# A change to a kernel

A Trainium2 kernel in raw Bass. Each change is traced through the code before it is run; then its result is given, and at the end why.

## The inputs

From the reference program:

~~~python
D_MODEL = 1024
BATCH = 1
SEQ = 256
DEPTH = 2
HEAD_DIM = 64
N_A_LAYERS = DEPTH // 2
N_B_LAYERS = DEPTH - N_A_LAYERS
DIFF_HEADS = D_MODEL // (2 * HEAD_DIM)
DIL_GROUPS = ((128, 1), (512, 4), (2048, 16))
N_GROUPS = len(DIL_GROUPS)
DIL_HEADS = D_MODEL // HEAD_DIM
D_FF = 4 * D_MODEL
ROPE_THETA = 10000.0
BLOCK = 128
LAM_STD = 0.1
EPS = 1e-6
MEM_LEN = 256
CONV_WIDTH = 256
CONV_K = 3
RET_HEADS = 4
RET_QK_DIM = 64
RET_V_DIM = 128
RET_CHUNK = 128
RET_QK = RET_HEADS * RET_QK_DIM
RET_V = RET_HEADS * RET_V_DIM
ROPE_BASE = 10000.0
SG_GROUPS = 4
SG_GROUP_DIM = 64
SG_WIDTH = SG_GROUPS * SG_GROUP_DIM
SG_CHUNK = 128
N_BRANCH = 3
XA_HEADS = 4
XA_HEAD_DIM = D_MODEL // XA_HEADS
D_FF_2 = -(-8 * D_MODEL // (3 * 256)) * 256
IN_WIDTHS = (CONV_WIDTH, CONV_WIDTH, CONV_WIDTH,
             RET_QK, RET_QK, RET_V, RET_V,
             2 * SG_WIDTH,
             N_BRANCH * D_MODEL)
IN_COLS = int(sum(IN_WIDTHS))
_drawn_inputs = setup_inputs
def setup_inputs(seed=0):
    out = dict(first_inputs(seed))
    for name, value in second_inputs(seed + 1).items():
        if name != "x":
            out[name + "_2"] = value
    return out
def setup_inputs(seed=0):
    import zlib
    import numpy as np
    out = dict(_drawn_inputs(seed))
    spreads = {}
    factors = {'a_k_gain': 3.268,
     'a_lam_q1': 8.0,
     'a_sub_gain': 2.84,
     'kv_norm': 8.0,
     'kv_k_gain': 8.0,
     'b_norm': 8.0,
     'b_q_gain': 8.0,
     'norm_mix_2': 3.604,
     'ret_gn_2': 8.0,
     'sg_ln_2': 8.0,
     'norm_xa_2': 8.0,
     'norm_mem_2': 8.0,
     'norm_ffn_2': 5.353,
     'final_norm_2': 2.854}
    for name, (base, spread) in spreads.items():
        noise = np.random.default_rng([zlib.crc32(name.encode()), seed]).standard_normal(out[name].shape)
        drawn = base * np.exp(spread * noise) if base else spread * noise
        out[name] = __import__('jax').numpy.asarray(drawn.astype(out[name].dtype))
    for name, factor in factors.items():
        out[name] = (out[name] * factor).astype(out[name].dtype)
    return out
~~~

## The kernel

This version passes the check below. Parts that the changes do not touch are left out, as marked.

~~~python
import math
from contextlib import ExitStack
import numpy as np
import concourse.bass as bass
from concourse import mybir
from concourse.alu_op_type import AluOpType as ALU
ACT = mybir.ActivationFunctionType
F32, F32R, BF16, I32 = mybir.dt.float32, mybir.dt.float32r, mybir.dt.bfloat16, mybir.dt.int32
X = mybir.AxisListType.X
P = 128
EPS = 1e-6
RAW, SPLIT = 3, 3
AHEAD = SPLIT - 1
TILE = 2048
# ... lines 15 to 17 left out
LOWEST = -3.0e38
# ... lines 19 to 28 left out
    def mark(self, name, key=None, by=1):
        s = self.sem(name)
        self.count[name] += by
        if key is not None:
            assert key not in self.seen, key
            self.seen[key] = (name, self.count[name])
        return s, by
    def at(self, *key):
        if self.known is None:
            self.asked.add(key)
            return self.sem("unknown"), 1
        name, value = self.known[key]
        return self.sem(name), value
# ... lines 42 to 61 left out
def build(nc, a, a_c, out, known):
    S, D = a["x"].shape[1:]
    T = S // P
    KD = D // P
    FF = a["m_w_up"].shape[2]
    FF2 = a["w1_2"].shape[2]
    L2 = a["w_in_2"].shape[0]
    G3 = a["kv_k_gain"].shape[0]
    ctx = ExitStack()
    with ctx:
        M = Marks(nc, ctx, known)
        mark, at = M.mark, M.at
        def sb(name, shape, dt=F32):
            return ctx.enter_context(nc.sbuf_tensor(name, shape, dt))
        def sb_twice(name, shape):
            with nc.sbuf_tensor(name, shape, F32) as exact:
                pass
            return exact, sb(f"{name}_rounded", shape, F32R)
        raw = sb("raw", [P, RAW, TILE])
        whi = sb("whi", [P, SPLIT, TILE], F32R)
        wlo = sb("wlo", [P, SPLIT, TILE], F32R)
        x = sb("x_res", [P, T, D])
        nat, nat_r = sb_twice("nat", [P, T, D])
        h_both = sb("h_both", [P, KD, 2, S], F32R)
# ... lines 86 to 92 stand in the diff
        gT = sb("gT", [P, 160])
        st = sb("st", [P, 64])
        nw = sb("nw", [P, 4, 16])
        rst = sb("rst", [P, 8])
        rsp = sb("rsp", [P, T])
        msp = sb("msp", [P, 2, T])
        rqk = sb("rqk", [P, 2, T, 8])
        mx = sb("mx", [P, 8])
        power = sb("power", [P, 1])
# ... lines 102 to 113 left out
        ps = ctx.enter_context(nc.psum_tensor("ps", [P, 8, 512], F32))
        ACC, TB, SC, OB = 0, 2, 4, 6
# ... lines 116 to 163 left out
        for half in range(2):
# ... lines 165 to 173 left out
        NG = FF2 // 256
# ... lines 175 to 196 left out
        qkT = [take(4, S) for _ in range(2)]
# ... lines 198 to 222 left out
        mst, dst = take(T, 16), take(T, 16)
# ... lines 224 to 251 left out
        gfin = kmf[:, 0:D]
        fin = vm
# ... lines 254 to 287 left out
        SCALE = 64 ** -0.5
        SEGS = [(0, 128), (128, 384)]
        NA, NU = 2, len(units)
        def prob(i, p, h):
            return prT[h][:, 1, :] if p % 2 else pr[:, h, :]
# ... lines 293 to 317 left out
        def _(sp):
# ... lines 319 to 321 left out
            for m, (kc, cols, srcs) in enumerate(tiles):
# ... lines 323 to 326 left out
                if m < 2:
                    for t in range(T):
                        last = sp.dma_start(x[:, t, m * 512:(m + 1) * 512], a["x"][0, t * P:(t + 1) * P, m * 512:(m + 1) * 512])
                        last.then_inc(*mark(f"x_loaded{m}", ("xload", m) if t == T - 1 else None, 16))
# ... lines 331 to 343 left out
                if m == RAW + 1:
                    sp.wait_ge(*at("masks"))
                    sp.dma_start(memr, a["mem_2"][0].rearrange("(t p) d -> p t d", p=P)).then_inc(
                        *mark("mem_loaded", ("mem",), 16))
                if m == MB + 29:
                    sp.wait_ge(*at("b av", 0, 3))
                    sp.wait_ge(*at("mem turned stored"))
                    sp.dma_start(mem2.rearrange("p k s -> p (k s)"), mem_turned).then_inc(*mark("mem_loaded", ("mem 2",), 16))
            for t in range(T):
                for n in range(2):
                    cols = slice(n * 512, (n + 1) * 512)
                    sp.wait_ge(*at("final", t, n))
                    sp.dma_start(out[0, t * P:(t + 1) * P, cols], fin[:, t, cols]).then_inc(*mark("stored", ("stored", t, n), 16))
            sp.wait_ge(*at("stored", T - 1, 1))
        @block.tensor
        def _(pe):
# ... lines 360 to 377 left out
            def tile(h, k0, banks, start, stop, turned=None, free=None, mid=None, early=None, by_block=False, event="T free"):
                m = c.m
                kc, cols, _ = tiles[m]
                hi, lo = h
                if m not in PARTS:
                    pe.wait_ge(*at("lo", m))
                n = min(512, cols)
                halves = range(cols // n)
                for outer in range(T) if by_block else halves:
                    for inner in halves if by_block else range(T):
# ... lines 388 to 390 left out
                        if by_block and t == half == 1:
                            for part_ in range(2):
# ... lines 393 to 400 left out
                                ins.then_inc(*mark("products", ("acc", m, t, half) if part_ else ("acc first", m)))
                            continue
                        for k in range(kc):
                            if turned is not None and t == half == 0:
                                pe.wait_ge(*at(event if k % 2 else event + " 0", turned + (k0 + k) // 2))
                            if m in PARTS and t == 0 and k % (kc // PARTS[m]) == 0:
                                pe.wait_ge(*at(*part("lo", m, k * PARTS[m] // kc)))
# ... lines 408 to 414 left out
                            if k == kc - 1:
                                ins.then_inc(*mark("products", ("acc", m, t, half)))
# ... lines 417 to 446 left out
            def scores(i, p):
                if p:
                    pe.wait_ge(*at("exp", i, p - 1))
                elif i:
                    pe.wait_ge(*at("exp", i - 1, 3))
                pe.wait_ge(*at("T free", uq[i] + p // 2))
                pe.wait_ge(*at("T free", uk[i] + p // 2))
                for t in range(T):
# ... lines 455 to 465 stand in the diff
                transposes([prob(i, p, 0)[:, j * P:(j + 1) * P] for j in range(3)])
            def av(i, p):
# ... lines 468 to 535 left out
            def b_turn_p(half, i):
                bu[half, i] = turned_at["b p", half, i] = c.tu
                for h in range(2):
                    pe.wait_ge(*(at("b prob", half, i) if h else at("b prob 0", half, i)))
# ... lines 540 to 559 left out
            def b_hook(hook):
                half, step, p, turned = b_steps(hook)
# ... lines 562 to 569 left out
            def up_chunk(turned=None, early=None, slot=None, n=0, mid=None, h=hT[0]):
                ch = c.ch
                hi, lo = h
                for k0 in (0, 4):
                    m = c.m
                    pe.wait_ge(*at("lo", m))
                    for nb in range(4):
                        if k0 == 0 and nb % 2 == 0:
                            pe.wait_ge(*at("acc free", ch - 1, nb // 2))
                        for k in range(4):
                            if turned is not None and nb == 0:
                                pe.wait_ge(*at("T free" if k % 2 else "T free 0", turned + (k0 + k) // 2))
                            w = k * 512 + nb * P
                            acc = ps[:, ACC + nb // 2, (nb % 2) * S:(nb % 2 + 1) * S]
                            wh, wl = whi[:, m % SPLIT, w:w + P], wlo[:, m % SPLIT, w:w + P]
                            xh, xl = hi[:, k0 + k, :], lo[:, k0 + k, :]
                            pe.matmul(acc, wh, xh, start=k0 == k == nb % 2 == 0, stop=False)
                            pe.matmul(acc, wh, xl, start=False, stop=False)
                            ins = pe.matmul(acc, wl, xh, start=False, stop=k0 == 4 and k == 3 and nb % 2 == 1)
                        if nb % 2:
                            ins.then_inc(*mark("products", ("acc", m, nb // 2, 0)))
                        if early is not None and k0 == 0 and nb == 1:
                            early()
                        if mid is not None and nb == 1:
                            mid(n + k0 // 4)
                    c.m += 1
                    if k0 == 4:
                        c.ch += 1
                    if slot is not None:
                        slot(n + k0 // 4)
            def up_apart(banks, turned=None, early=None, second=False):
                ch = c.ch
# ... lines 602 to 625 stand in the diff
                G = FF // 512
                up_apart(UP_FIRST, tx[v], lambda: x_half(v, 1))
                for j in range(1, G + 1):
                    if j < G:
                        up_apart(UP_LATER, second=j == 1)
                    for i in range(2):
                        last = j == G and i == 1
                        pe.wait_ge(*at("up lo", v, j - 1, i))
                        tile(hT[1], 4 * ((j - 1) % 2) + 2 * i, DN, j == 1 and i == 0, last, None, None,
                             (lambda: x_half(v + 1, 0)) if last else None)
# ... lines 636 to 716 left out
            for l in range(L2):
# ... lines 718 to 816 left out
                def xa_values(h):
                    pe.wait_ge(*at("T free", up_[h]))
                    if h >= 2:
                        pe.wait_ge(*at("xo lo", l, h - 2))
# ... lines 821 to 850 left out
                for h in range(2):
                    pe.wait_ge(*at("xo lo", l, h))
# ... lines 853 to 858 left out
                for h in (2, 3):
                    pe.wait_ge(*at("xo lo", l, h))
# ... lines 861 to 868 left out
                ins.then_inc(*mark("row_turned", ("r turned", l)))
                for j in range(1, NG + 1):
                    if j < NG:
                        up_apart(UP_LATER, second=j == 1)
                    pe.wait_ge(*at("ff lo", l, j - 1))
# ... lines 874 to 878 left out
        def _(act):
            c = Walk()
            sc = nc.scalar
            CP = ACT.Copy
            def split(m):
# ... lines 884 to 886 left out
                if m >= SPLIT:
                    act.wait_ge(*at("acc", m - SPLIT, T - 1, tiles[m - SPLIT][1] // 1024))
                sc.activation(whi[:, m % SPLIT, :], raw[:, m % RAW, :], CP).then_inc(*mark("hi_ready", ("hi", m)))
            def split_part(m, j):
                act.wait_ge(*at(*part_landed(m, j)))
                cols = part_of(m, j)
                sc.activation(whi[:, m, cols], raw[:, m, cols], CP).then_inc(*mark("hi_ready", part("hi", m, j)))
            def tick():
                split(c.m + AHEAD)
                c.m += 1
            def hi_of(dst, gain=None, n=512, by_place=False):
# ... lines 898 to 900 left out
                if gain is None:
                    ins = sc.activation(dst, b, CP)
                else:
                    for j in range(2):
                        d, s = dst[:, j, :], b[:, j, :]
# ... lines 906 to 911 stand in the diff
                for g in range(nk // 2):
                    d = dst[0][:, first + 2 * g:first + 2 * g + 2, :]
                    hi_of(d, None if gain is None else (lambda j: gain(2 * g + j)), 512, by_place)
# ... lines 915 to 917 left out
            def kv_hi(n):
                for k in range(4 * n, 4 * n + 4):
                    u = turned_at["b x"] + k // 2
                    act.wait_ge(*at("b in", u))
                    ins = sc.activation(by_position(hT[1][0][:, k, :]), by_token(ps[:, bank_of(u), k % 2 * S:(k % 2 + 1) * S]), CP,
                                        scale=gcol("kv", k))
                    if k % 2:
                        ins.then_inc(*mark("hi_turned", ("kv hi", u)))
            def plain(dst, n=512):
# ... lines 927 to 931 left out
                sc.activation(dst, b, CP).then_inc(*mark("turned_a", ("T free", u)))
# ... lines 933 to 943 left out
            def begin(v, junk):
                tick()
                x_half(v, 1)
                stats(v, junk)
                if v == 2:
                    kv_hi(0)
            def out_of_acc(fn, dst, rs=None, n=512, ts=range(T)):
                ch, m = c.ch, c.m - 1
                if rs is not None:
                    act.wait_ge(*at(*rs[1]))
                for t in ts:
                    act.wait_ge(*at("acc", m, t, 0))
                    scale = 1.0 if rs is None else rs[0][:, t:t + 1]
                    ins = sc.activation(dst(t), ps[:, ACC + t, 0:n], fn, scale=scale)
# ... lines 958 to 962 left out
            def exps(i, p):
                act.wait_ge(*at("negmax", i, p))
                for t in range(T):
# ... lines 966 to 972 stand in the diff
                act.wait_ge(*at("b negmax", half, i))
                if i >= 2 or half:
                    act.wait_ge(*at("T", turned_at["b p", half, i - 2] + 1 if i >= 2 else turned_at["b p", 0, 6 + i] + 1))
                for h in range(2):
                    ins = sc.activation(b_pr[i % 2][:, h, :], ps[:, SC + 2 * (i % 2) + h, :], ACT.Exp,
                                        bias=b_neg[:, i % 2, h:h + 1], accum_out=b_den[:, i % 2, h:h + 1])
                ins.then_inc(*mark("exps", ("b exp", half, i)))
            def b_out(half, p):
# ... lines 981 to 983 left out
                if half:
                    sc.activation(by_token(hT[1][0][:, 4 + p, :]), src, CP).then_inc(*mark("hi_turned", ("T hi", u)))
                else:
                    sc.activation(by_token(b_o[:, p, :]), src, CP).then_inc(*mark("turned_a", ("T free", u)))
            def b_hook(hook):
                half, step, p, turned = b_steps(hook)
# ... lines 990 to 1004 left out
                if hook in B_MEM_TURNS:
# ... lines 1006 to 1008 left out
                    for k in range(4 * B_MEM_TURNS[hook], 4 * B_MEM_TURNS[hook] + 4):
                        sc.activation(hT[0][0][:, k, :], mem2[:, k, :], CP, scale=gcol("mem1", k)).then_inc(
                            *mark("memory_hi", ("mem 2 hi", k)))
            def b_products(n):
# ... lines 1013 to 1028 left out
                elif n < B_PRODUCTS + 4:
# ... lines 1030 to 1032 left out
                    for b in range(2):
                        act.wait_ge(*at("acc", MB + n, b, 0))
                        sc.activation(k2s[k][:, b, :], ps[:, ACC + b, :], CP).then_inc(*mark("acc_out_a", ("acc free", c.ch, b)))
# ... lines 1036 to 1051 left out
            def mlp(v, l):
                G = FF // 512
                for j in range(G + 1):
                    if j < G:
# ... lines 1056 to 1061 left out
                        for b in range(2):
# ... lines 1063 to 1066 left out
                            sc.activation(up_c[:, b, :].rearrange("p (k s) -> p k s", k=2), ps[:, first:first + 2, S:2 * S], CP).then_inc(
                                *mark("low_products", ("up low", v, j, b)))
                        c.ch += 1
                        for b in range(2):
                            act.wait_ge(*at("up", v, j, b))
                            k = 4 * (j % 2) + 2 * b
                            sc.activation(hT[1][0][:, k:k + 2, :].rearrange("p k s -> p (k s)"), up_q[:, b, :], CP).then_inc(
# ... lines 1074 to 1076 left out
                        tick()
                x_half(v + 1, 0)
# ... lines 1079 to 1085 stand in the diff
            turn(2, hT[0], lambda k: gcol("a_norm", 2 + k), 2)
            for j in range(1, PARTS[0]):
# ... lines 1088 to 1092 left out
            def heads_turned(s, i):
                c.tu = turned_at["qk"[s], i]
                for g in range(2):
                    plain(qkT[s][:, 2 * g:2 * g + 2, :].rearrange("p k s -> p (k s)"))
            def a_turned(n):
# ... lines 1098 to 1104 left out
                if n in MEM_TURNS:
                    half = MEM_TURNS[n]
                    c.tu = turned_at["mem", half]
                    for k in range(4 * half, 4 * half + 4, 2):
                        u = c.tu
                        hi_of(hT[1][0][:, k:k + 2, :], lambda j: gcol("mem0", k + j))
                        sc.activation(mem_t[:, k:k + 2, :].rearrange("p k s -> p (k s)"), ps[:, bank_of(u), :], CP).then_inc(
# ... lines 1112 to 1116 left out
            def a_products(n):
# ... lines 1118 to 1137 left out
                elif n < A_UNITS + 4:
                    k = 4 * ((n - A_UNITS) // 2)
                    for b in range(2):
                        act.wait_ge(*at("acc", n, b, 0))
                        sc.activation(kms[:, k + 2 * b:k + 2 * b + 2, :].rearrange("p k s -> p (k s)"), ps[:, ACC + b, :], CP).then_inc(
# ... lines 1143 to 1145 left out
                else:
                    k = (n - A_UNITS - 4) // 2
                    if k == 0:
                        act.wait_ge(*at("mem turned stored"))
                    out_of_acc(CP, lambda tt: vms[:, tt, 512 * k:512 * k + 512])
                    same[("mem values", 0, k)] = ("acc free", c.ch - 1, 1)
            def a_squares(i):
# ... lines 1153 to 1155 left out
                for t in range(T):
                    act.wait_ge(*at("av", i, 3))
                    if i == 0:
                        sc.activation(nat[:, t, 0:512], ps[:, OB + t, :], CP).then_inc(*mark("heads_out", ("o out", 0, t)))
# ... lines 1160 to 1164 left out
            for n in range(A_OUT):
# ... lines 1166 to 1177 left out
                if n == 0:
                    act.wait_ge(*at("constants 2"))
                    sc.activation(maskb[:], wide[:, 0:384 + 2 * 512], CP).then_inc(
# ... lines 1181 to 1183 left out
                if n == 5:
                    act.wait_ge(*at("lam dots"))
                    sc.activation(lamt[:, 2:4], lamt[:, 0:2], ACT.Exp).then_inc(*mark("lam_exps", ("lam exps",)))
# ... lines 1187 to 1205 left out
            for n in range(B_OUT):
# ... lines 1207 to 1216 left out
                if n == B_PRODUCTS + 1:
# ... lines 1218 to 1220 left out
                    sc.activation(hT[1][0][:, 0:4, :].rearrange("p k s -> p (k s)"), b_o.rearrange("p k s -> p (k s)"), CP).then_inc(
# ... lines 1222 to 1227 left out
            junk2 = pnf[:, 4608:5632]
            for l in range(L2):
# ... lines 1230 to 1258 left out
                for gi in range(6):
# ... lines 1260 to 1273 left out
                    if gi == 2:
                        for t in range(T):
                            act.wait_ge(*at("ret av", l, 1))
                            sc.activation(on[:, t, :], ps[:, OB + t, :], CP).then_inc(
# ... lines 1278 to 1286 left out
                def memory_hi(to, loaded, name):
# ... lines 1288 to 1290 left out
                    sc.activation(to, loaded, CP).then_inc(*mark("memory_hi", (name, l)))
# ... lines 1292 to 1300 left out
                def xq_hi(h):
                    act.wait_ge(*at("acc", c.m - 1, h % 2, 0))
                    sc.activation(q_hi[:, 2 * h:2 * h + 2, :].rearrange("p k s -> p (k s)"), ps[:, ACC + h % 2, :], CP).then_inc(
# ... lines 1304 to 1318 left out
                def xo_hi(h):
                    act.wait_ge(*at("xav", l, h))
                    sc.activation(hT[1][0][:, 2 * h:2 * h + 2, :].rearrange("p k s -> p (k s)"), ps[:, OB + h % 2, :], CP).then_inc(
# ... lines 1322 to 1347 left out
                c.ch += 1
                c.tu = turned_at["xa end", l] - 2
# ... lines 1350 to 1359 stand in the diff
                            act.wait_ge(*at("acc", m, b, 0))
                            if j:
                                act.wait_ge(*at("acc free", c.ch - 1, b))
                            first = (UP_LATER if j else UP_FIRST)[2 * b]
                            sc.activation(f_low[b], ps[:, first:first + 2, S:2 * S], CP).then_inc(*mark("low_products", ("ff low", l, j, b)))
                        ff_low(0)
                        if j == 0:
                            ff_low(1)
                            act.wait_ge(*at("r turned", l))
                            sc.activation(r_row, ps[:, SC, 0:S], CP).then_inc(*mark("row_scales_turned", ("r row", l)))
                        act.wait_ge(*at("ff scaled", l, j))
# ... lines 1371 to 1376 stand in the diff
                        c.ch += 1
                    if j:
                        tick()
                x_half(v + 3, 0)
            v = VMIX[L2 - 1] + 3
            for t in range(T):
                for n in range(2):
# ... lines 1384 to 1388 left out
                    sc.activation(junk2[:, 0:512], x[:, t, n * 512:(n + 1) * 512], ACT.Square, scale=D ** -0.5,
                                  accum_out=st[:, 2 * t + n:2 * t + n + 1]).then_inc(*mark("sumsq", ("sumsq half", t, n)))
            for part_ in range(2):
                act.wait_ge(*at("x last", part_))
# ... lines 1393 to 1396 left out
            for n in range(2):
                act.wait_ge(*at("gained", 0, n))
                part_ = fin[:, 0, n * 512:(n + 1) * 512]
                sc.activation(part_, part_, CP, scale=rsp[:, 0:1]).then_inc(*mark("final_ready_a", ("final", 0, n)))
            act.wait_ge(*at("root", 1))
            act.wait_ge(*at("gained", 1, 1))
            sc.activation(fin[:, 1, 512:1024], fin[:, 1, 512:1024], CP, scale=rsp[:, 1:2]).then_inc(
# ... lines 1404 to 1406 left out
        def _(dve):
            c = Walk()
            vec = nc.vector
            def split(m):
# ... lines 1411 to 1414 left out
                vec.tensor_tensor(wlo[:, m % SPLIT, :], raw[:, m % RAW, :], whi[:, m % SPLIT, :], ALU.subtract).then_inc(
                    *mark("lo_ready", ("lo", m)))
            def split_part(m, j):
# ... lines 1418 to 1420 left out
                vec.tensor_tensor(wlo[:, m, cols], raw[:, m, cols], whi[:, m, cols], ALU.subtract).then_inc(
                    *mark("lo_ready", part("lo", m, j)))
            def tick():
                split(c.m + AHEAD)
                c.m += 1
# ... lines 1426 to 1434 stand in the diff
                    for j in range(2):
# ... lines 1436 to 1441 stand in the diff
                ins.then_inc(*mark("lo_turned", (done, u)))
                c.tu += 1
            def turn(nk, h, gain=None, first=0, by_place=False):
                for g in range(nk // 2):
                    hi, lo = [b[:, first + 2 * g:first + 2 * g + 2, :] for b in h]
                    lo_of(hi, lo, None if gain is None else (lambda j: gain(2 * g + j)), 512, by_place)
# ... lines 1448 to 1450 left out
            def kv_lo(n):
                for k in range(4 * n, 4 * n + 4):
                    u = turned_at["b x"] + k // 2
                    dve.wait_ge(*at("kv hi", u))
                    hi, lo = [by_position(h[:, k, :]) for h in hT[1]]
                    ins = vec.scalar_tensor_tensor(lo, by_token(ps[:, bank_of(u), k % 2 * S:(k % 2 + 1) * S]), gcol("kv", k), hi,
# ... lines 1457 to 1479 left out
            def begin(v):
                x_half(v, 1)
                tick()
                row_rms(v)
# ... lines 1484 to 1506 left out
                vec.tensor_tensor(v, v, bc(rqk[:, s], 3, 64), ALU.mult).then_inc(*mark("heads_rotated", ("rope", i, s)))
            def maxes(i, p):
# ... lines 1509 to 1519 stand in the diff
                rec4 = rec4s[p % 2]
                if p == 0 and i == 0:
# ... lines 1522 to 1525 left out
                for t in range(T):
                    a0, b0 = SEGS[t]
                    ins = vec.tensor_scalar(prob(i, p, 1)[:, a0:b0], prob(i, p, 1)[:, a0:b0], rec4[:, t, 1:2], None, ALU.mult)
                settle(dve, ins, "a_steps", "p1", i, p)
                for t in range(T):
                    a0, b0 = SEGS[t]
                    ins = vec.scalar_tensor_tensor(prob(i, p, 0)[:, a0:b0], prob(i, p, 0)[:, a0:b0], rec4[:, t, 0:1], prob(i, p, 1)[:, a0:b0],
                                                   ALU.mult, ALU.add)
                ins.then_inc(*mark("a_ready", ("a", i, p)))
            def norm_o(i):
                for t in range(T):
                    dve.wait_ge(*at("o sq", i, t))
                settle(dve, vec.tensor_reduce(st[:, 40:48].rearrange("p (t h) -> p t h", t=T),
                                              sq.rearrange("p t (h d) -> p t h d", d=P), X, ALU.add),
# ... lines 1540 to 1547 left out
                    src = heads(ps[:, OB + t, :], P) if i else o
                    vec.tensor_tensor(o, src, bc(st[:, 48 + 4 * t:52 + 4 * t], 2, P), ALU.mult).then_inc(
                        *mark("heads_normed", ("o", i, t)))
# ... lines 1551 to 1558 stand in the diff
                                                   b_max[:, i % 2, h:h + 1])
                settle(dve, ins, "maxes", "b max", half, i)
                vec.tensor_scalar(b_neg[:, i % 2], b_max[:, i % 2], -1.0, None, ALU.mult).then_inc(
                    *mark("negmaxes", ("b negmax", half, i)))
            def b_reciprocal(half, i):
                dve.wait_ge(*at("b exp", half, i))
                settle(dve, vec.reciprocal(b_rec[:, i % 2], b_den[:, i % 2]), "reciprocals", "b rec", half, i)
                vec.tensor_scalar(b_pr[i % 2][:, 0, :], b_pr[i % 2][:, 0, :], b_rec[:, i % 2, 0:1], None, ALU.mult).then_inc(
                    *mark("first_shares", ("b prob 0", half, i)))
            def b_hook(hook, between=None):
                half, step, p, turned = b_steps(hook)
                if p is not None and half:
# ... lines 1571 to 1574 left out
                if step is not None:
# ... lines 1576 to 1578 left out
                if turned is not None and half:
                    u = turned_at["b p", half, turned] + 1
                    dve.wait_ge(*at("T", u))
                    vec.tensor_copy(b_pT[turned % 2][:, 1, :], ps[:, TB + u % 2, :]).then_inc(*mark("turned_v", ("T free", u)))
# ... lines 1583 to 1600 left out
            def chunks_to_x(v, second_half=False):
                tick()
                if second_half:
                    turn(4, hT[1], None, 4)
                tick()
# ... lines 1606 to 1612 stand in the diff
                        xx = x[:, t, n * 512:(n + 1) * 512]
                        if scale is None:
                            ins = vec.tensor_tensor(xx, ps[:, DN[t][n], :], xx, ALU.add)
# ... lines 1616 to 1623 stand in the diff
            def mlp(v, l):
                G = FF // 512
                for j in range(G + 1):
                    if j == 0:
                        x_half(v, 1)
                    if j < G:
                        tick()
                        tick()
                        for b in range(2):
                            if j:
                                dve.wait_ge(*at("up lo", v, j - 1, b))
# ... lines 1635 to 1642 left out
                        for b in range(2):
                            dve.wait_ge(*at("up hi", v, j, b))
                            k = 4 * (j % 2) + 2 * b
                            hi, lo = [h[:, k:k + 2, :].rearrange("p k s -> p (k s)") for h in hT[1]]
                            vec.tensor_tensor(lo, up_q[:, b, :], hi, ALU.subtract).then_inc(*mark("up_lo", ("up lo", v, j, b)))
# ... lines 1648 to 1687 left out
            def lambda_dots():
# ... lines 1689 to 1691 left out
                vec.tensor_reduce(lamt[:, 1:2], lamv[:, 2], X, ALU.add).then_inc(*mark("lambda_steps", ("lam dots",)))
# ... lines 1693 to 1696 left out
            for n in range(A_OUT):
# ... lines 1698 to 1732 left out
                if n in MEM_TURNS:
                    half = MEM_TURNS[n]
                    c.tu = turned_at["mem", half]
                    for k in range(4 * half, 4 * half + 4, 2):
                        dve.wait_ge(*at("mem kept", c.tu))
                        hi, lo = [h[:, k:k + 2, :] for h in hT[1]]
# ... lines 1739 to 1742 left out
            for t in range(T):
                dve.wait_ge(*at("acc", A_OUT - 1, t, 0))
                xx = x[:, t, 512:1024]
                vec.tensor_tensor(xx, ps[:, SC + t, :], xx, ALU.add).then_inc(*mark("residual", ("x", 1, t, 1)))
            mlp(1, 0)
            for n in range(B_OUT):
# ... lines 1749 to 1758 left out
                if 0 < n <= B_PRODUCTS:
                    half, kind, g = b_chunk(n - (n % 2 == 0))
                    i, s = NA + G3 * half + g, int(kind == "k")
                    if kind != "v" and n % 2:
                        second = lambda: heads_rms(i, s)
                    elif kind != "v":
                        first, second = (lambda: rotate_heads(i, s)), (lambda: rotate_sums(i, s))
# ... lines 1766 to 1772 left out
                if n == B_PRODUCTS + 1:
                    dve.wait_ge(*at("b o hi"))
                    hi, lo = [h[:, 0:4, :].rearrange("p k s -> p (k s)") for h in hT[1]]
# ... lines 1776 to 1784 left out
            for l in range(L2):
# ... lines 1786 to 1911 left out
                last = c.m
# ... lines 1913 to 1922 left out
                def memory_lo(loaded, lo, hi, hi_key, key):
                    dve.wait_ge(*at(hi_key, l))
                    vec.tensor_tensor(lo, loaded, hi, ALU.subtract).then_inc(*mark("memory_lo", (key, l)))
# ... lines 1926 to 1932 left out
                def xq_lo(h):
                    dve.wait_ge(*at("q hi", l, h))
                    hi, lo = [b[:, 2 * h:2 * h + 2, :].rearrange("p k s -> p (k s)") for b in (q_hi, q_lo)]
                    vec.tensor_tensor(lo, ps[:, ACC + h % 2, :], hi, ALU.subtract).then_inc(*mark("q_split", ("q split", l, h)))
# ... lines 1937 to 1943 left out
                def xmax(h):
                    dve.wait_ge(*at("xscores", l, h))
                    dve.wait_ge(*at("xroot", l))
                    big = st[:, 60 + 2 * (h % 2):62 + 2 * (h % 2)]
# ... lines 1948 to 1950 left out
                    vec.tensor_tensor(mx[:, o:o + 2], big, rst[:, 6:8], ALU.mult).then_inc(*mark("negmaxes", ("xnegmax", l, h)))
# ... lines 1952 to 1958 left out
                def xo_lo(h):
                    dve.wait_ge(*at("xo hi", l, h))
                    hi, lo = [b[:, 2 * h:2 * h + 2, :].rearrange("p k s -> p (k s)") for b in hT[1]]
                    vec.tensor_tensor(lo, ps[:, OB + h % 2, :], hi, ALU.subtract).then_inc(*mark("o_split", ("xo lo", l, h)))
# ... lines 1963 to 1994 left out
                for t in range(T):
                    dve.wait_ge(*at("acc", turned_at["xa tile", l], t, 0))
                    xx = x[:, t, 512:1024]
                    vec.tensor_tensor(xx, ps[:, SC + t, :], xx, ALU.add).then_inc(*mark("residual", ("x", v + 2, t, 1)))
                o = 2 * ((v + 2) % 2)
                for j in range(NG + 1):
                    if j < NG:
# ... lines 2002 to 2022 left out
                        settle(dve, vec.tensor_tensor(f_u, f_s, f_b, ALU.mult), "ff_ready", "ff", l, j)
                        dve.wait_ge(*at("ff hi", l, j))
# ... lines 2025 to 2034 stand in the diff
                cols = slice(n * 512, (n + 1) * 512)
                dve.wait_ge(*at("acc", c.m, t, n))
                vec.tensor_tensor(x[:, t, cols], ps[:, DN[t][n], :], x[:, t, cols], ALU.add).then_inc(*mark("residual", ("x", v, t, n)))
            def gained(t, n):
                cols = slice(n * 512, (n + 1) * 512)
                dve.wait_ge(*at("x", v, t, n))
                vec.tensor_tensor(fin[:, t, cols], x[:, t, cols], gfin[:, cols], ALU.mult).then_inc(*mark("gained", ("gained", t, n)))
            for n in range(2):
                residual(0, n)
                gained(0, n)
            residual(1, 0)
            for part_ in range(2):
                cols = slice(512 + part_ * S, 512 + (part_ + 1) * S)
                dve.wait_ge(*(at("acc", c.m, 1, 1) if part_ else at("acc first", c.m)))
                if part_ == 0:
# ... lines 2050 to 2061 stand in the diff
        def _(pool):
            g_ = nc.gpsimd
            def rotate(src, d_a, d_b, cos, sin, name, key):
# ... lines 2065 to 2110 left out
            g_.tensor_tensor(rsp[:], msp[:, 0], power[:].to_broadcast([P, T]), ALU.pow).then_inc(*mark("row_scales", ("rsp",)))
# ... lines 2112 to 2130 left out
            pool.dma_start(tril, a_c["c_tril"]).then_inc(*mark("late_loaded", ("late",), 16))
# ... lines 2132 to 2154 left out
            pool.wait_ge(*at("x", VMIX[L2 - 1] + 2, T - 1, 1))
            pool.dma_start(gfin, a["final_norm_2"].partition_broadcast(P)).then_inc(*mark("final_gain_loaded", ("gfin",), 16))
# ... lines 2157 to 2159 left out
            g_.tensor_tensor(rsp[:, 0:1], msp[:, 0, 0:1], power[:], ALU.pow).then_inc(*mark("row_scales", ("root", 0)))
# ... lines 2161 to 2165 left out
            g_.tensor_tensor(rsp[:, 1:2], msp[:, 0, 1:2], power[:], ALU.pow).then_inc(*mark("row_scales", ("root", 1)))
# ... lines 2167 to 2170 left out
    T = S // P
# ... lines 2172 to 2201 left out
    S, G3 = inputs["x"].shape[1], inputs["kv_k_gain"].shape[0]
# ... lines 2203 to 2220 left out
~~~

## The check

Each version is built for the chip and then run in the instruction-level simulator with its race detector on. The run must end, and the outputs must be finite and agree with the reference within bounds. A version can fail by a data race, a semaphore race, a deadlock, NaN or inf, wrong values, a read of memory that it has not written, or a refusal by the build. The simulator fills memory that was never written with NaN and refuses most reads of bytes that still belong to an earlier tile.

## Change 1, to the kernel above

~~~diff
--- before.py
+++ after.py
@@ -86,7 +86,6 @@
         hT = [(h_both[:, :, 0, :], h_both[:, :, 1, :]), (sb("hT1_hi", [P, KD, S], F32R), sb("hT1_lo", [P, KD, S], F32R))]
         wide, wide_r = sb_twice("wide", [P, 2 * 3072])
         ident = sb("ident", [P, P])
-        identb = sb("identb", [P, P], BF16)
         maskb = sb("maskb", [P, 384 + 2 * 512], BF16)
         cs = sb("cs", [P, 2, T, 64])
         lamt = sb("lamt", [P, 8])
@@ -455,11 +454,8 @@
                     a0, b0 = SEGS[t]
                     for h in range(2):
                         r = slice(64 * h, 64 * h + 64)
-                        pe.matmul(ps[:, SC + h, a0:b0], qkT[0][r, p, t * P:(t + 1) * P],
-                                  qkT[1][r, p, 0:b0 - a0], start=t == 0, stop=False)
-                pe.wait_ge(*at("masks"))
-                for h in range(2):
-                    ins = pe.matmul(ps[:, SC + h, 0:384], identb[:], maskb[:, 0:384], start=False, stop=True)
+                        ins = pe.matmul(ps[:, SC + h, a0:b0], qkT[0][r, p, t * P:(t + 1) * P],
+                                        qkT[1][r, p, 0:b0 - a0], start=True, stop=True)
                 ins.then_inc(*mark("scored", ("scores", i, p)))
             def turn_p(i, p):
                 pe.wait_ge(*at("a", i, p))
@@ -602,24 +598,38 @@
                 hi = hT[0][0]
                 for k0 in (0, 4):
                     m = c.m
-                    pe.wait_ge(*at("lo", m))
-                    for nb in range(4):
-                        if k0 == 0 and (nb % 2 == 0 or early is not None and nb < 2) and not (second and nb == 0):
-                            pe.wait_ge(*at("acc free", ch - 1, nb if early is not None and nb < 2 else nb // 2))
-                        for k in range(4):
-                            if turned is not None and nb == 0:
-                                pe.wait_ge(*at("T free" if k % 2 else "T free 0", turned + (k0 + k) // 2))
-                            w = k * 512 + nb * P
-                            pe.matmul(ps[:, banks[nb], :], whi[:, m % SPLIT, w:w + P], h_both[:, k0 + k, :, :], start=k0 == k == 0,
-                                      stop=False)
-                        for k in range(4):
-                            w = k * 512 + nb * P
-                            ins = pe.matmul(ps[:, banks[nb], 0:S], wlo[:, m % SPLIT, w:w + P], hi[:, k0 + k, :], start=False,
-                                            stop=k0 == 4 and k == 3)
-                        if nb % 2:
-                            ins.then_inc(*mark("products", ("acc", m, nb // 2, 0)))
-                        if early is not None and k0 == 0 and nb == 1:
-                            early()
+                    def doubles():
+                        pe.wait_ge(*at("hi", m))
+                        for nb in range(4):
+                            if k0 == 0 and (nb % 2 == 0 or early is not None and nb < 2) and not (second and nb == 0):
+                                pe.wait_ge(*at("acc free", ch - 1, 0 if second else nb if early is not None and nb < 2 else nb // 2))
+                            for k in range(4):
+                                if turned is not None and k0 == nb == 0:
+                                    pe.wait_ge(*at("T free" if k % 2 else "T free 0", turned + k // 2))
+                                w = k * 512 + nb * P
+                                ins = pe.matmul(ps[:, banks[nb], :], whi[:, m % SPLIT, w:w + P], h_both[:, k0 + k, :, :],
+                                                start=k0 == k == 0, stop=k0 == 4 and k == 3)
+                            if k0 == 4 and nb % 2:
+                                ins.then_inc(*mark("products", ("acc", m, nb // 2, 0)))
+                            if early is not None and k0 == 0 and nb == 2:
+                                early()
+                    def singles():
+                        pe.wait_ge(*at("lo", m))
+                        for nb in range(4):
+                            for k in range(4):
+                                if turned is not None and k0 == 4 and nb == 0:
+                                    pe.wait_ge(*at("T free" if k % 2 else "T free 0", turned + (k0 + k) // 2))
+                                w = k * 512 + nb * P
+                                ins = pe.matmul(ps[:, banks[nb], 0:S], wlo[:, m % SPLIT, w:w + P], hi[:, k0 + k, :], start=False,
+                                                stop=False)
+                            if k0 == 0 and nb % 2:
+                                ins.then_inc(*mark("products", ("acc", m, nb // 2, 0)))
+                    if k0 == 0:
+                        doubles()
+                        singles()
+                    else:
+                        singles()
+                        doubles()
                     c.m += 1
                 c.ch += 1
             def mlp(v):
@@ -906,6 +916,8 @@
                         if by_place:
                             d, s = by_position(d), by_token(s)
                         ins = sc.activation(d, s, CP, scale=gain(j))
+                        if j == 0:
+                            ins.then_inc(*mark("hi_turned", ("T hi 0", u)))
                 ins.then_inc(*mark("hi_turned", ("T hi", u)))
                 c.tu += 1
             def turn(nk, dst, gain=None, first=0, by_place=False):
@@ -966,7 +978,7 @@
                     a0, b0 = SEGS[t]
                     for h in range(2):
                         hh = 2 * p + h
-                        ins = sc.activation(prob(i, p, h)[:, a0:b0], ps[:, SC + h, a0:b0], ACT.Exp, scale=SCALE,
+                        ins = sc.activation(prob(i, p, h)[:, a0:b0], ps[:, SC + h, a0:b0], ACT.Exp,
                                             bias=mst[:, t, hh:hh + 1], accum_out=dst[:, t, hh:hh + 1])
                 ins.then_inc(*mark("exps", ("exp", i, p)))
             def b_exps(half, i):
@@ -1079,7 +1091,6 @@
             for t in range(2):
                 skip()
             act.wait_ge(*at("constants"))
-            sc.activation(identb[:], ident[:], CP)
             act.wait_ge(*at("gains"))
             turn(2, hT[0], lambda k: gcol("a_norm", k))
             split_part(0, 0)
@@ -1350,10 +1361,10 @@
                 x_half(v + 2, 0)
                 for j in range(NG + 1):
                     if j < NG:
-                        if j:
+                        if j == 0:
+                            begin(v + 2, junk2)
+                        elif j > 1:
                             tick()
-                        else:
-                            begin(v + 2, junk2)
                         tick()
                         m = c.m - 1
                         def ff_low(b):
@@ -1371,6 +1382,8 @@
                         sc.activation(f_s, f_a, ACT.Sigmoid).then_inc(*mark("sigmoids", ("fsig", l, j)))
                         if j:
                             ff_low(1)
+                        if j == 0:
+                            tick()
                         act.wait_ge(*at("ff", l, j))
                         k = 2 * (j % 2)
                         sc.activation(hT[1][0][:, k:k + 2, :], f_u, CP).then_inc(*mark("ff_hi", ("ff hi", l, j)))
@@ -1426,9 +1439,9 @@
             def lo_of(hi, lo, gain=None, n=512, by_place=False):
                 u = c.tu
                 done = "b in" if by_place else "T free"
-                dve.wait_ge(*at("T hi", u))
                 b = ps[:, bank_of(u), 0:n].rearrange("p (k s) -> p k s", s=S)
                 if gain is None:
+                    dve.wait_ge(*at("T hi", u))
                     ins = vec.tensor_tensor(lo, b, hi, ALU.subtract)
                     same[(done + " 0", u)] = (done, u)
                 else:
@@ -1436,6 +1449,7 @@
                         l_, b_, h_ = lo[:, j, :], b[:, j, :], hi[:, j, :]
                         if by_place:
                             l_, b_, h_ = by_position(l_), by_token(b_), by_position(h_)
+                        dve.wait_ge(*at("T hi" if j else "T hi 0", u))
                         ins = vec.scalar_tensor_tensor(l_, b_, gain(j), h_, ALU.mult, ALU.subtract)
                         if j == 0:
                             ins.then_inc(*mark("lo_turned", (done + " 0", u)))
@@ -1509,11 +1523,15 @@
                 hh = 2 * p
                 big = mx[:, 4 * (p % 2):4 * (p % 2) + 4]
                 dve.wait_ge(*at("scores", i, p))
+                if i == p == 0:
+                    dve.wait_ge(*at("masks"))
                 for t in range(T):
                     a0, b0 = SEGS[t]
-                    ins = vec.tensor_reduce(big[:, 2 * t:2 * t + 2], ps[:, SC:SC + 2, a0:b0], X, ALU.max)
+                    for h in range(2):
+                        ins = vec.tensor_tensor_reduce(ps[:, SC + h, a0:b0], ps[:, SC + h, a0:b0], maskb[:, a0:b0], SCALE, LOWEST,
+                                                       ALU.add, ALU.max, big[:, 2 * t + h:2 * t + h + 1])
                 settle(dve, ins, "maxes", "max", i, p)
-                vec.tensor_scalar(mst[:, :, hh:hh + 2], big.rearrange("p (t h) -> p t h", t=T), -SCALE, None,
+                vec.tensor_scalar(mst[:, :, hh:hh + 2], big.rearrange("p (t h) -> p t h", t=T), -1.0, None,
                                   ALU.mult).then_inc(*mark("negmaxes", ("negmax", i, p)))
             def combine_a(i, p):
                 dve.wait_ge(*at("exp", i, p))
@@ -1551,8 +1569,6 @@
             def b_maxes(half, i):
                 bank = SC + 2 * (i % 2)
                 dve.wait_ge(*at("b scores", half, i))
-                if half == i == 0:
-                    dve.wait_ge(*at("masks"))
                 seen = maskb[:, 384 + 512 * (i % 2):896 + 512 * (i % 2)]
                 for h in range(2):
                     ins = vec.tensor_tensor_reduce(ps[:, bank + h, :], ps[:, bank + h, :], seen, SCALE, LOWEST, ALU.add, ALU.max,
@@ -1606,7 +1622,7 @@
                 add_chunk(v, 0, c.m - 1)
                 tick()
                 last_to_x(v)
-            def down_to_x(v, scale=None):
+            def down_to_x(v, scale=None, late=False):
                 def add_half(n):
                     for t in range(T):
                         dve.wait_ge(*at("acc", last, t, n))
@@ -1616,8 +1632,10 @@
                         else:
                             ins = vec.scalar_tensor_tensor(xx, ps[:, DN[t][n], :], scale[:, t:t + 1], xx, ALU.mult, ALU.add)
                         ins.then_inc(*mark("residual", ("x", v, t, n)))
-                last = c.m
+                last = c.m + late
                 add_half(0)
+                if late:
+                    tick()
                 x_half(v, 0)
                 add_half(1)
                 tick()
@@ -2025,10 +2043,10 @@
                         hi, lo = [h[:, 2 * (j % 2):2 * (j % 2) + 2, :] for h in hT[1]]
                         vec.tensor_tensor(lo, f_u, hi, ALU.subtract).then_inc(*mark("ff_lo", ("ff lo", l, j)))
                         c.ch += 1
-                    if 0 < j < NG:
+                    if 0 < j < NG - (l < L2 - 1):
                         tick()
                 if l < L2 - 1:
-                    down_to_x(v + 3)
+                    down_to_x(v + 3, late=True)
             v = VMIX[L2 - 1] + 3
             dve.wait_ge(*at("gfin"))
             def residual(t, n):
@@ -2050,12 +2068,11 @@
                     settle(dve, vec.tensor_tensor(x[:, 1, 512:1024], ps[:, DN[1][1], :], x[:, 1, 512:1024], ALU.add), "residual", "x last", 0)
                 else:
                     settle(dve, vec.tensor_tensor(x[:, 1, cols], ps[:, ACC, 0:S], x[:, 1, cols], ALU.add), "residual", "x last", 1)
-            gained(1, 0)
             vec.tensor_tensor(fin[:, 1, 512:1024], x[:, 1, 512:1024], gfin[:, 512:1024], ALU.mult).then_inc(*mark("gained", ("gained", 1, 1)))
             c.m += 1
             dve.wait_ge(*at("root", 1))
-            dve.wait_ge(*at("gained", 1, 0))
-            vec.tensor_scalar(fin[:, 1, 0:512], fin[:, 1, 0:512], rsp[:, 1:2], None, ALU.mult).then_inc(
+            dve.wait_ge(*at("x", v, 1, 0))
+            vec.scalar_tensor_tensor(fin[:, 1, 0:512], x[:, 1, 0:512], rsp[:, 1:2], gfin[:, 0:512], ALU.mult, ALU.mult).then_inc(
                 *mark("final_ready_v", ("final", 1, 0)))
             assert c.m == NT
         @block.gpsimd
~~~

### Trace

1. Hunks in order.
- a. `identb` removed.
- b. PE `scores`: mask matmul and `pe.wait_ge(*at("masks"))` removed; every score matmul into `ps[:, SC + h, a0:b0]` gets `start=True, stop=True`.
- c. PE `up_apart`: split into `doubles` (waits "hi") and `singles` (waits "lo"); "acc free" index, "T free" waits, `early` and `stop` move.
- d. ACT `hi_of`: new mark ("T hi 0", u) after j == 0.
- e. ACT `exps`: `scale=SCALE` dropped.
- f. ACT copy into `identb` removed.
- g. ACT feed-forward loop: the first `tick()` of trip j == 1 moves into trip j == 0.
- h. DVE `lo_of`: j == 0 waits "T hi 0", j == 1 waits "T hi".
- i. DVE `maxes`: in-place `tensor_tensor_reduce` on banks SC, SC+1 with `maskb`; factor -1.0; "masks" wait added.
- j. `b_maxes` loses its "masks" wait.
- k. `down_to_x(late)` and the DVE tick condition.
- l. Final scaling of `fin[:, 1, 0:512]` fused.

2. Hunk b, PSUM bits. SC = 4. For t = 0 the matmul writes bank 4+h, columns 0:128; for t = 1 columns 128:384, also with `start=True`. Does the second start destroy the first block? The Trainium skill, PSUM — Partial Sum Buffer, states that a first matmul clears the written bits over the bank and not the data. Nothing accumulates afterwards, so columns 0:128 keep their scores. The mark "scores" sits on the last matmul, and matmuls complete in program order.

3. Hunks i, e, j, values and waits. The new call has the argument order of the printed `b_maxes` call: out, in, mask, SCALE, LOWEST, add, max, accumulator. There the negation is -1.0 and `b_exps` has no scale, which fixes the meaning as scaled masked scores written back and their maximum. The new `maxes` and `exps` agree with that. The index `big[:, 2*t+h]` matches the `(t h)` rearrange. One PSUM input of fp32, one SBUF input: legal. ACT reads the banks after "negmax", which follows `settle` on the last reduce. `maskb` is written by ACT at n == 0; DVE waits "masks" at i == p == 0, and `b_maxes` comes later in the same DVE stream, so that wait covers it. PE no longer reads `maskb`.

4. Hunks a, f. The printed uses of `identb` are both removed; whether a left-out line uses it cannot be seen.

5. Hunks d and h, the half-bank handoff. The bank is one tensor slice: `b = ps[:, bank_of(u), 0:n].rearrange("p (k s) -> p k s", s=S)` with n = 512, S = 256. So `b[:, 0, :]` is columns 0:256 and `b[:, 1, :]` columns 256:512 of the same 2 KiB bank, all 128 partitions.
- ACT j = 0: `sc.activation(d, s, CP, scale=gain(j))` reads columns 0:256, then increments `hi_turned` as ("T hi 0", u).
- ACT j = 1: reads columns 256:512 of that bank at once; no wait stands between the two in the printed loop.
- DVE j = 0: `dve.wait_ge(*at("T hi" if j else "T hi 0", u))` passes on the first increment, then `scalar_tensor_tensor(l_, b_, gain(j), h_, ...)` reads columns 0:256 of the bank.

6. Is DVE's j = 0 read ordered against ACT's j = 1 read? Before the change `dve.wait_ge(*at("T hi", u))` stood above both DVE reads, so ACT had left the bank entirely. After it, DVE j = 0 is ordered only behind ACT j = 0. ACT j = 1 does not wait on DVE: "T free 0" is raised by that very DVE instruction and the printed waiters are on PE. The Trainium skill, PSUM — Partial Sum Buffer, states that two different engines on one bank and quadrant collide, ScalarE read against VectorE read included, even on disjoint columns, and that guarding goes by bank. Both reads cover all four quadrants. The pair is unordered on every schedule.

7. When is it reached? ACT runs `turn(2, hT[0], lambda k: gcol("a_norm", k))` right after the "gains" wait, a call with a gain, so `hi_of` takes the two-part branch at the first turn of x. The DVE call matching it is left out, but the printed `turn` and `lo_of` take the gain branch for such a turn, as must the memory turns with `gcol("mem0", k + j)`. The SBUF side is sound: `h_` for j = 0 is written by ACT j = 0. The semaphore side too: each increment of `hi_turned` comes from ACT in order, and the counts are recomputed by `mark`. The conflict is in PSUM, early in layer A.

8. Hunk c, accumulation. k0 = 0: `doubles` starts each bank at k = 0 over 512 columns, `singles` adds to 0:256. k0 = 4: `singles` adds, `doubles` adds and stops at k = 3. All products remain. "acc" marks fall on the last phase of each tile: `singles` for k0 = 0, `doubles` for k0 = 4; ("acc", m, 1, 0) still ends all reads of `whi` and `wlo`. With k0 = 4, `singles` at nb = 0 waits "T free 0" for k = 0, 2 and "T free" for k = 1, 3, covering units turned+2 and turned+3 before `doubles` reads both halves. `early()` moves to after nb = 2, still before k0 = 4. With `early`, waits at nb = 0, 1, 2 are on indices 0, 1, 1 as before.

9. Hunk c, `second`. At nb = 2 the wait becomes ("acc free", ch-1, 0) where it was index 1. Whether banks `UP_LATER[2:4]` overlap `UP_FIRST[2:4]` depends on left-out constants, so this stays a possible race, met no sooner than the first `mlp`.

10. Hunk g. Ticks in trips 0 and 1 total four before and after. In trip 1 one `tick()` brings c.m to the same value, so `m = c.m - 1` is unchanged; in trip 0 `m` is taken before the added tick. The moved `split` waits on "acc" of tile m+2-3 of the first chunk, already produced, so no cycle shows. If NG were 1 the count would differ; FF2 = 2816 gives NG = 11.

11. Hunk k. For l = 0 the tick at j = 10 is skipped, c.m is one lower, `last = c.m + late` restores the value, and `tick()` runs after `add_half(0)`. The delayed split produces the low part of a tile past `last` (split at index last-1+2), so PE's tile `last` does not need it.

12. Hunk l. `fin[:, 1, 0:512] = x * rsp * gfin`, after "root" 1 and ("x", v, 1, 0); "gfin" was waited above. The key ("gained", 1, 0) has no printed waiter left: ACT waits ("gained", 0, n) and ("gained", 1, 1). All operands start at partition 0.

13. Weighing. Steps 2, 3, 8, 10, 11 and 12 close. Step 9 is possible and late. Steps 5 to 7 give an unordered ScalarE read and VectorE read of one PSUM bank, certain on every schedule and met at the first gained turn. The forecast is a PSUM bank conflict reported as a data race; the remaining doubt is whether the detector counts two reads at disjoint columns.

Verdict before the run: it fails with a data race (chance of passing: 22 in 100).

### Result

The version failed with a data race.

~~~text
PsumBankConflict: PSUM bank conflict (core 0): DVE READ(ps) and the earlier Activation READ(ps) both use PSUM bank 2, partitions 0-31, and nothing orders them: the earlier instruction is Activation instruction #2 and engine DVE is only synchronized with Activation instructions through #1.
Prior Instruction I-11045 : ACT Activation out=[dt.float32r@h_both_set+512:[[4096, 128], [1, 256]]] in=[dt.float32@ps_set+1280:[[4096, 128], [1, 256]], 0, dt.float32@gT_set+1:[[160, 128], [1, 1]], 0] func=ActivationFunctionType.Copy  update:S[hi_turned]++1
Current Instruction I-13383 : DVE TensorScalarPtr wait:S[hi_turned]>=1 out=[dt.float32r@h_both_set+256:[[4096, 128], [1, 256]]] in=[dt.float32@ps_set+1024:[[4096, 128], [1, 256]], dt.float32@gT_set:[[160, 128], [1, 1]], dt.float32r@h_both_set:[[4096, 128], [1, 256]]] op0=AluOpType.mult reverse0=False op1=AluOpType.subtract reverse1=False apply_transpose=False is_tensor_scalar_addr=False is_scalar_tensor_tensor=True is_tensor_tensor_scan=False negate_second_output=False  update:S[lo_turned]++1
~~~

## Trying a fix

Steps 5 to 7 found it: DVE in `lo_of`, released by `hi_turned` >= 1 ("T hi 0"), reads bank 2 at `ps` offset 1024 while Activation #2 reads offset 1280. Both reads must wait for "T hi"; the early mark then has no waiter.

~~~diff
--- before.py
+++ after.py
@@ -917,6 +917,4 @@
                             d, s = by_position(d), by_token(s)
                         ins = sc.activation(d, s, CP, scale=gain(j))
-                        if j == 0:
-                            ins.then_inc(*mark("hi_turned", ("T hi 0", u)))
                 ins.then_inc(*mark("hi_turned", ("T hi", u)))
                 c.tu += 1
@@ -1450,5 +1448,5 @@
                         if by_place:
                             l_, b_, h_ = by_position(l_), by_token(b_), by_position(h_)
-                        dve.wait_ge(*at("T hi" if j else "T hi 0", u))
+                        dve.wait_ge(*at("T hi", u))
                         ins = vec.scalar_tensor_tensor(l_, b_, gain(j), h_, ALU.mult, ALU.subtract)
                         if j == 0:
~~~

The count for "T hi" is reached only after ACT's second read, so every DVE read in `lo_of` follows both ACT reads of its bank. PE still gets "T free 0" after the first low half. No memory is added, and `mark` recomputes the counts. The remaining risk is a fault that this early one hid, chiefly the "acc free" index 0 at nb = 2 in `up_apart`, which rests on left-out bank constants. Chance of passing: 70 in 100.

The patched version passed the check.

The run confirms that waiting for "T hi" before both DVE reads clears the reported conflict; the patched version was not run on a chip. The patch cures the fault. It gives up hunk d and the early handoff of hunk h: ACT's second half and DVE's first half no longer overlap. The other hunks stay and passed together, so none is proven alone, the "acc free" index 0 in `up_apart` included.

## Why change 1 failed

The deciding rule is in the Trainium skill, PSUM — Partial Sum Buffer: two engines may not use one bank and quadrant at once, read against read and disjoint columns included. Before the change, `dve.wait_ge(*at("T hi", u))` above both DVE reads kept them apart.

A chip could be harmed (not run): by that page, reads that overlap in time raise `PSUM_COLLISION` and mostly return wrong data.

The trace in hindsight. Steps 5 and 6 decided it. Step 10 has two slips that do not touch the verdict. With the `tick()` under the closing `if j:`, trips 0 and 1 hold five ticks before and after, not four. At the moved `tick()` c.m is `m` + 1, with `m` as set in that trip, so its `split` waits on "acc" of tile `m` itself; that tile is still in the first chunk. The doubt in step 13 is settled: the detector counts two reads at disjoint columns. Step 7 inferred a left-out DVE call; the wait value 1 and the gains `gT_set` and `gT_set+1` bear out the first gained turn. Step 4 rested on left-out uses of `identb`, step 9 on left-out bank constants, step 12 on printed waiters alone. The patched version keeps the removal of `identb`, the `second` wait on index 0 and the fused final scaling, so none of them fails the check; that pass settles nothing about the chip.

To carry over. When a handoff between two of TensorE, ScalarE and VectorE is split into finer marks, check whether the parts lie in one PSUM bank and touch the same 32-partition quadrant. If so, each access by one engine must be ordered before or after each access by the other to that bank and quadrant, even when both only read and the columns differ.
